# A change to a kernel

A Trainium2 kernel in Tile. Each change is traced through the code before it is run; then its result is given, and at the end why.

## The inputs

From the reference program:

~~~python
D_MODEL = 1024
BATCH = 1
SEQ = 512
DEPTH = 1
MEM_LEN = 256
POOL_WIDTH = D_MODEL // 2
POOL_WINDOWS = (2, 4, 8, 16)
POOL_GROUPS = len(POOL_WINDOWS)
POOL_GROUP_WIDTH = POOL_WIDTH // POOL_GROUPS
DIFF_HEADS = 4
DIFF_HEAD_DIM = 64
DIFF_V_DIM = 2 * DIFF_HEAD_DIM
Q_WIDTH = DIFF_HEADS * 2 * DIFF_HEAD_DIM
ATTN_WIDTH = DIFF_HEADS * DIFF_V_DIM
MIX_WIDTH = POOL_WIDTH + ATTN_WIDTH
IN_PROJ_WIDTH = POOL_WIDTH + 2 * Q_WIDTH + ATTN_WIDTH + MIX_WIDTH
Q_BLOCK = 128
ROPE_THETA = 10000.0
CROSS_HEADS = 4
CROSS_HEAD_DIM = D_MODEL // CROSS_HEADS
D_FF = 4 * D_MODEL
NORM_EPS = 1e-6
NEG_BIG = -1e30
kernel_name = "hybrid_pool_diffattn_gated_block"
_drawn_inputs = setup_inputs
def setup_inputs(seed: int = 0) -> dict:
    key = jax.random.key(seed)
    ks = jax.random.split(key, 24)
    f32 = jnp.float32
    def nrm(k, shape, scale):
        return jax.random.normal(k, shape, f32) * scale
    def gain(k, shape):
        return 1.0 + 0.02 * jax.random.normal(k, shape, f32)
    L = DEPTH
    return {
        "x": jax.random.normal(ks[0], (BATCH, SEQ, D_MODEL), f32),
        "mem": jax.random.normal(ks[1], (BATCH, MEM_LEN, D_MODEL), f32),
        "g_mix": gain(ks[2], (L, D_MODEL)),
        "w_in": nrm(ks[3], (L, D_MODEL, IN_PROJ_WIDTH), D_MODEL ** -0.5),
        "w_pool": nrm(ks[4], (L, POOL_GROUPS, POOL_GROUP_WIDTH, POOL_GROUP_WIDTH), POOL_GROUP_WIDTH ** -0.5),
        "pool_scale": gain(ks[5], (L, POOL_WIDTH)),
        "lambda_q1": nrm(ks[6], (L, DIFF_HEAD_DIM), 0.1),
        "lambda_k1": nrm(ks[7], (L, DIFF_HEAD_DIM), 0.1),
        "lambda_q2": nrm(ks[8], (L, DIFF_HEAD_DIM), 0.1),
        "lambda_k2": nrm(ks[9], (L, DIFF_HEAD_DIM), 0.1),
        "g_subln": gain(ks[10], (L, DIFF_V_DIM)),
        "w_out": nrm(ks[11], (L, MIX_WIDTH, D_MODEL), MIX_WIDTH ** -0.5),
        "g_cross": gain(ks[12], (L, D_MODEL)),
        "g_mem": gain(ks[13], (L, D_MODEL)),
        "w_cq": nrm(ks[14], (L, D_MODEL, D_MODEL), D_MODEL ** -0.5),
        "w_ckv": nrm(ks[15], (L, D_MODEL, 2 * D_MODEL), D_MODEL ** -0.5),
        "w_co": nrm(ks[16], (L, D_MODEL, D_MODEL), D_MODEL ** -0.5),
        "g_mlp": gain(ks[17], (L, D_MODEL)),
        "w_up": nrm(ks[18], (L, D_MODEL, D_FF), D_MODEL ** -0.5),
        "w_down": nrm(ks[19], (L, D_FF, D_MODEL), D_FF ** -0.5),
        "g_final": gain(ks[20], (D_MODEL,)),
    }
def setup_inputs(seed=0):
    import zlib
    import numpy as np
    out = dict(_drawn_inputs(seed))
    spreads = {}
    factors = {'g_mix': 4.334,
     'pool_scale': 8.0,
     'lambda_q1': 6.903,
     'lambda_k2': 8.0,
     'g_subln': 24.222,
     'g_cross': 8.0,
     'g_mem': 8.0,
     'g_mlp': 12.853,
     'g_final': 8.795}
    for name, (base, spread) in spreads.items():
        noise = np.random.default_rng([zlib.crc32(name.encode()), seed]).standard_normal(out[name].shape)
        drawn = base * np.exp(spread * noise) if base else spread * noise
        out[name] = jnp.asarray(drawn.astype(out[name].dtype))
    for name, factor in factors.items():
        out[name] = (out[name] * factor).astype(out[name].dtype)
    return out
~~~

## The kernel

This version passes the check below. Parts that the changes do not touch are left out, as marked.

~~~python
import heapq
import math
from contextlib import ExitStack, nullcontext
import numpy as np
import concourse.bass as bass
import concourse.tile as tile
from concourse import mybir
from concourse._compat import with_exitstack
F32 = mybir.dt.float32
F32R = mybir.dt.float32r
AF = mybir.ActivationFunctionType
ALU = mybir.AluOpType
AX = mybir.AxisListType
P = 128
T = 512
D = 1024
KC = D // P
NT = T // P
M = 256
MT = M // P
FF = 4096
NG = FF // (P * KC)
H = 4
EPS = 1e-6
LAM_INIT = 0.8 - 0.6 * math.exp(-0.3 * 0)
WINDOWS = (2, 4, 8, 16)
PAD = 16
START, SPACE, SOFTMAX, ATTEND, FINISH, POOLING = 20, 6, 15, 3, 6, 23
MEMIN, EARLY, LATE = 16, [4, 5, 6, 0, 1], [2, 7, 3]
WARM = 8
ON_POOL = (1, 3, 5, 7), (1, 3, 5)
STAT1, STATM, TURN = 16, 20, 5
RIGHT_START, RIGHT_SPACE = 12, 10
CO_ORDER = 0, 4, 1, 5, 2, 6, 3, 7
PARTS = "A11", "A12", "A21", "A22"
ORDER = "A11", "A12", "s1", "s2", "s3", "A22", "s4"
CHAIN_ORDER = "A11", "s3", "s2", "A12", "s1", "A22", "s4"
CHAIN_LIST = "A11", "s3", "s1", "s2", "A12", "A22", "s4"
FIRST_ORDER = "A11", "s1", "A12", "s2", "s3", "A22", "s4"
DOWN_ORDER = "A11", "s1", "s2", "A12", "s3", "s4", "A22"
PLAN = "k0 q0 q1 k1 q2 q3 g4 k2 g5 g6 k3 g7 u0 u1 u2 u3 g0 g1 g2 g3"
G_MIX, G_CROSS, G_MEM, G_MLP, PSCALE, GSUB, LAMS = 0, 8, 16, 24, 32, 36, 37
NG_COL = LAMS
NVEC = 4 * 64
COS, SIN, MASK, RCNT = 0, 512, 1024, 1536
NCST = RCNT + 4 * PAD
@with_exitstack
def block_kernel(ctx: ExitStack, tc: tile.TileContext, x0g, xT, memT, wv, wm, wst, wcq, wdn, wckv, wpool, vecs, csts, idn, gfin, out):
    nc = tc.nc
    ctx.enter_context(tc.manual_schedule(engines={mybir.EngineType.PE}))
    pool = ctx.enter_context(tc.tile_pool(name="sb", bufs=1))
    first, early = ExitStack(), ExitStack()
    stage = first.enter_context(tc.tile_pool(name="stage", bufs=1))
    apool = early.enter_context(tc.tile_pool(name="early", bufs=1))
    mid, late = {}, {}
    psum = ctx.enter_context(tc.tile_pool(name="ps", bufs=1, space=bass.MemoryType.PSUM))
    nc.scalar.add_instruction(
        mybir.InstLoadActFuncSet(
            name=nc.get_next_instruction_name(), act_func_set_id=6, ins=[], outs=[],
            engine=mybir.EngineType.Activation,
# ... lines 61 to 63 left out
    def nm(s):
        uid[0] += 1
        return f"{s}_{uid[0]}"
    EARLY_TAGS = ("at", "gate", "padu", "pad", "cst")
    STAGE_TAGS = ("tmp", "ss", "rstd", "rrow", "rscr", "ssm", "mrstd")
    LATE_TAGS = ("tmp", "mraw", "mhl", "sums", "few", "raws")
    MID_TAGS = ("mfac", "mraw")
    def sb(tag, shape, bufs, dt=F32):
        if tag in MID_TAGS and not late:
            return mid["pool"].tile(shape, dt, tag=tag, name=nm(tag), bufs=bufs)
        if tag in STAGE_TAGS and not late:
            return stage.tile(shape, dt, tag=tag, name=nm(tag), bufs=bufs)
        p = apool if tag in EARLY_TAGS else late["pool"] if tag in LATE_TAGS else pool
        return p.tile(shape, dt, tag=tag, name=nm(tag), bufs=bufs)
    def tmp(dt=F32):
        return sb("tmp", [P, T], 3 if late else 10, dt)
    def small(n=1):
        return sb("small", [P, 4], 24)[:, :n]
    def pair(tag, bufs):
        return sb(tag, [P, 2, T], bufs, F32R)
    def ps(tag, bufs):
        return psum.tile([P, T], F32, tag=tag, name=nm(tag), bufs=bufs)
    def acc():
        return ps("acc", 2)
    def f(ap):
        return ap.bitcast(F32)
    V = nc.vector
    G = nc.gpsimd
    WPOOL = ()
    ROPE_E, MERGE_E, MLO_E, ZLO_E = G, G, G, G
    S = nc.scalar
    def mm3(o, lh, ll, rh, rl, start, stop, free=False):
        nc.tensor.matmul(o, lh, rh, start=start, stop=False, skip_group_check=free)
        nc.tensor.matmul(o, lh, rl, start=False, stop=False, skip_group_check=free)
        nc.tensor.matmul(o, ll, rh, start=False, stop=stop, skip_group_check=free)
    def split(hi, lo, src, eng=V):
        S.copy(hi, src)
        eng.tensor_tensor(lo, src, f(hi), op=ALU.subtract)
    home = sb("vx", [P, 608], 1)
    vx = home[:, :NG_COL + T]
    vec = vx[:, :NG_COL]
    cst = sb("cst", [P, NCST], 1)
    FIRST = NG_COL + M
    nc.sync.dma_start(vx[:, :FIRST], x0g[:, :FIRST])
    cos_r = cst[:, COS:COS + T]
    sin_r = cst[:, SIN:SIN + T]
    mask = cst[:, MASK:MASK + T]
    ident = sb("ident", [P, P], 1)
    idle = tmp(mybir.dt.bfloat16)
    V.memset(idle, 0.0)
    warm = ps("acc", 2)
    for j in range(WARM):
        nc.tensor.matmul(warm, idle[:, :P], idle, start=j == 0, stop=j == WARM - 1)
    eps = home[:, 560:561]
    V.memset(eps, EPS)
    one_f = sb("onef", [P, P], 1)
    V.memset(one_f, 1.0)
    ones = sb("ones", [P, P], 1, F32R)
    V.tensor_copy(ones, one_f)
    blocks = []
    def add(src):
        blocks.append(src)
        return len(blocks) - 1
    raw, ready, made = {}, {}, set()
    def fetch(key, src, tag, bufs):
        if key not in raw:
            raw[key] = sb(tag, [P, D], bufs)
            nc.sync.dma_start(raw[key], src)
        return raw[key]
    def part(key, name):
        n = PARTS.index(name)
        if key[0] == "dn":
            return wdn[KC * key[1] + 2 * n + key[3]]
        return (wcq if key[0] == "cq" else wst)[4 * key[1] + n]
    def sibling(key, name):
        return key[:2] + (name,) + key[3:]
    def load(i):
        if i >= len(blocks):
            return
        key = blocks[i]
        if isinstance(key, tuple):
            name, n = key[2], 3 if key[0] == "cq" else 5
            if name in ("s1", "s3"):
                first, then = ("A22", "A21") if name == "s1" else ("A21", "A11")
                if key not in raw:
                    r = fetch(key, part(key, first), "mraw", n)
                    nc.gpsimd.dma_start(r, part(key, then), accum_op=ALU.add)
            elif name in PARTS:
                fetch(key, part(key, name), "mraw" if name == "A11" else "wraw", n if name == "A11" else 3)
        elif i < 2 and i not in raw:
            r = raw[i] = sb("wraw", [P, D], 3)
            nc.sync.dma_start(r[:, :T], blocks[i][:, :T])
            if i == 0:
                nc.sync.dma_start(vx[:, FIRST:], x0g[:, FIRST:])
            load_x(2 * i + 1)
            nc.sync.dma_start(r[:, T:], blocks[i][:, T:])
        else:
            fetch(i, blocks[i], "wraw", 3)
    def combined(key):
        if key[2] in ("s2", "s4"):
            r = raw[sibling(key, "s1")]
            if key[0] != "dn" or key[2] == "s2":
                V.tensor_tensor(r, r, raw[sibling(key, "A11" if key[2] == "s2" else "A12")], op=ALU.add)
            return r
        return raw[key]
    def prep(i):
        if i >= len(blocks) or i in made:
            return
        made.add(i)
        load(i)
        r = combined(blocks[i]) if isinstance(blocks[i], tuple) else raw[i]
        if i >= FIRST_UP and (i - FIRST_UP + 4) % 5 > 2:
            hi = sb("mhl", [P, D], 4, F32R)
            lo = sb("mhl", [P, D], 4, F32R)
        else:
            hi = sb("whi", [P, D], 3, F32R)
            lo = sb("wlo", [P, D], 3, F32R)
        if i == 0:
            V.tensor_copy(hi[:, :T], r[:, :T])
            V.tensor_tensor(lo[:, :T], r[:, :T], f(hi[:, :T]), op=ALU.subtract)
            split(hi[:, T:], lo[:, T:], r[:, T:])
        elif i == 1:
            for c in (slice(T), slice(T, D)):
                split(hi[:, c], lo[:, c], r[:, c])
        else:
            split(hi, lo, r, G if i in WPOOL else V)
        if isinstance(blocks[i], tuple) and blocks[i][0] == "dn" and blocks[i][2] == "s2":
            nc.gpsimd.dma_start(r, part(blocks[i], "A12"), accum_op=ALU.add)
        ready[i] = (hi, lo)
    def weights(i):
        far = 4 if i >= FIRST_UP else 0
        for j in range(i, i + 4 + far):
            if j < FIRST_CQ or (mid if j < FIRST_UP else late):
                load(j)
        for j in range(i, i + 3 + far // 4):
            if j < FIRST_CQ or (mid if j < FIRST_UP else late):
                prep(j)
        return ready.pop(i)
    def rsqrt(dst, ssum, scale, v, l, by=None):
        V.tensor_scalar(v, ssum, scale, EPS, op0=ALU.mult, op1=ALU.add)
        S.activation(l, ssum, AF.Ln, bias=eps, scale=scale)
        S.activation(dst, l, AF.Exp, scale=-0.5)
        S.activation(l, dst, AF.Square)
        V.scalar_tensor_tensor(l, l, -0.5, v, op0=ALU.mult, op1=ALU.mult)
        if by is not None:
            by(dst)
        V.scalar_tensor_tensor(dst, l, 1.5, dst, op0=ALU.add, op1=ALU.mult)
    def split_sq(sq, w, eng=V):
        hi = tmp(F32R)[:, :w]
        lo = tmp(F32R)[:, :w]
        split(hi, lo, sq, eng)
        return hi, lo
    def bcast_sum(o, hi, lo):
        nc.tensor.matmul(o, ones, hi, start=True, stop=False)
        nc.tensor.matmul(o, ones, lo, start=False, stop=True)
    def rstd_full(sp, scratch, w=T):
        o = ps("tr", 2)[:, :w]
        bcast_sum(o, *sp)
        r = sb("rstd", [P, w], 1) if w == T else sb("mrstd", [P, w], 1)[:, :w]
        rsqrt(r, o, 1.0 / D, scratch, tmp()[:, :w])
        return r
    def rstd_rows(sp, n):
        hi, lo = sp
        o = ps("tr", 2)
        for i in range(n):
            c = slice(i * P, (i + 1) * P)
            nc.tensor.matmul(o[:, 2 * i:2 * i + 2], hi[:, c], ones[:, :2], start=True, stop=False)
            nc.tensor.matmul(o[:, 2 * i:2 * i + 2], lo[:, c], ones[:, :2], start=False, stop=True)
        r = sb("rrow", [P, 16], 2)[:, :2 * n]
        rsqrt(r, o[:, :2 * n], 1.0 / D, sb("rscr", [P, 8], 4)[:, :2 * n], sb("rscr", [P, 8], 4)[:, :2 * n])
        return r
    def accumulate(ss, k, src, w=T):
        if k == 0:
            S.activation(ss, src, AF.Square)
        else:
            sq = tmp()[:, :w]
            S.activation(sq, src, AF.Square)
            V.tensor_tensor(ss, ss, sq, op=ALU.add)
    def scaled(hi, lo, src, g):
        S.activation(hi, src, AF.Copy, scale=g)
        V.scalar_tensor_tensor(lo, src, g, f(hi), op0=ALU.mult, op1=ALU.subtract)
    clock = [0]
    due = []
    def after(steps, fn, *args):
        heapq.heappush(due, (clock[0] + steps, uid[0], fn, args))
        uid[0] += 1
    def run_due():
        while due and due[0][0] <= clock[0]:
            _, _, fn, args = heapq.heappop(due)
            fn(*args)
    def tick(n=1):
        for _ in range(n):
            clock[0] += 1
            run_due()
    def flush():
        while due:
            clock[0] = max(clock[0], due[0][0])
            run_due()
    def tile_mm(o, w, rhs, ks=range(KC), first=True, last=True):
        ks = list(ks)
        for n, k in enumerate(ks):
            c = slice(k * P, (k + 1) * P)
            mm3(o, w[0][:, c], w[1][:, c], rhs[k][0], rhs[k][1],
                first and n == 0, last and n == len(ks) - 1)
            tick()
    WU, WQ, WK, WGATE, WOUT, WCO = 0, 4, 8, 12, 20, 28
    base = {"u": WU, "q": WQ, "k": WK, "g": WGATE}
    plan = [(e[0], int(e[1])) for e in
            PLAN.split()]
    where = {}
    for k in range(4):
        where["v", k] = add(wv[k])
    for kind, m in plan:
        where[kind, m] = add(wm[base[kind] + m])
    for m in range(KC):
        where["out", m] = add(wm[WOUT + m])
    for m in range(KC):
        where["mk", m] = add(wckv[m])
    for half in range(2):
        for k in range(4):
            where["mv", half, k] = add(wckv[KC + 4 * half + k])
    FIRST_CQ = len(blocks)
    for n in range(2):
# ... lines 287 to 290 left out
    FIRST_UP = len(blocks)
# ... lines 292 to 298 left out
    def W(*key):
        return weights(where[key])
# ... lines 301 to 303 left out
    st = {}
    def load_x(k):
        xr[k] = tmp()
        nc.sync.dma_start(xr[k], xT[:, k, :])
    def x_in(k):
        pr = pair("xg", 8)
        for c in (slice(M), slice(M, T)) if k == 0 else (slice(T),):
            scaled(pr[:, 0, c], pr[:, 1, c], xr[k][:, c], vec[:, G_MIX + k:G_MIX + k + 1])
        xg[k] = (pr[:, 0, :], pr[:, 1, :])
# ... lines 313 to 328 left out
        lam, lsum, gsub = few[:, :4], few[:, 4:8], few[:, 8:9]
# ... lines 330 to 338 left out
    def v_proj():
        o = [ps("sc", 3), ps("sc", 3), ps("sc", 3), ps("av", 1)]
        tbs = [slice(i * P, (i + 1) * P) for i in range(NT)]
        for b in range(4):
            wh, wl = W("v", b)
            for kk in range(2):
                k = 2 * b + kk
                if k not in xg:
                    x_in(k)
                c = slice(kk * T, (kk + 1) * T)
                for some in (range(2), range(2, NT)) if k == 0 else (range(NT),):
                    for i in some:
                        nc.tensor.matmul(o[i], xg[k][0][:, tbs[i]], wh[:, c], start=k == 0, stop=False)
                    for i in some:
                        nc.tensor.matmul(o[i], xg[k][1][:, tbs[i]], wh[:, c], start=False, stop=False)
                    for i in some:
                        nc.tensor.matmul(o[i], xg[k][0][:, tbs[i]], wl[:, c], start=False, stop=k == KC - 1)
                accumulate(ss, k, xr[k])
        sp = split_sq(ss, T)
        def stats():
            r = rstd_full(sp, ss)
            st["rstd"] = r
            rr = rstd_rows(sp, NT)
            V.tensor_tensor(cos_r, cos_r, r, op=ALU.mult)
            V.tensor_tensor(sin_r, sin_r, r, op=ALU.mult)
            vs = []
            for i in range(NT):
                vh = sb("vr", [P, T], 8, F32R)
                vl = sb("vr", [P, T], 8, F32R)
                scaled(vh, vl, o[i], rr[:, 2 * i:2 * i + 1])
                vs.append((vh, vl))
            st["v"] = vs
            lambdas()
        after(3, stats)
    def qk_proj(which, h):
        o = acc()
        tile_mm(o, W(which, h), xg)
        a, b = tmp(), tmp()
        for j in range(4):
            S.copy(b[32 * (j ^ 1):32 * (j ^ 1) + 32, :], o[32 * j:32 * j + 32, :])
        V.tensor_tensor(a, o, cos_r, op=ALU.mult)
        ROPE_E.tensor_tensor(b, b, sin_r, op=ALU.mult)
        nc.gpsimd.tensor_tensor(a, a, b, op=ALU.add)
        s = pair("s", 6)
        top, bot = slice(0, 64), slice(64, 128)
        S.copy(s[top, 0, :], a[top, :])
        V.tensor_tensor(s[bot, 0, :], a[top, :], f(s[top, 0, :]), op=ALU.subtract)
        S.copy(s[bot, 1, :], a[bot, :])
        V.tensor_tensor(s[top, 1, :], a[bot, :], f(s[bot, 1, :]), op=ALU.subtract)
        st[which, h] = s
        if which == "k":
            z = pair("s", 6)
            nc.sync.dma_start(f(z[top, :, :]), f(s[bot, :, :]))
            nc.sync.dma_start(f(z[bot, :, :]), f(s[top, :, :]))
            st["z", h] = z
    def scores(h, i):
        q, k, z = st["q", h], st["k", h], st["z", h]
        n = P * (i + 1)
        tb = slice(i * P, (i + 1) * P)
        es, sm = [], small(2)
        for c in range(2):
            o = ps("sc", 3)
            nc.tensor.matmul(o[:, :n], q[:, c, tb], k[:, c, :n], start=True, stop=False)
            nc.tensor.matmul(o[:, :n], q[:, c, tb], z[:, c, :n], start=False, stop=True)
            e, mn = tmp(), small()
            with tc.high_priority():
                V.tensor_tensor_reduce(e[:, :n], o[:, :n], mask[:, T - n:], -0.125, 3.0e38,
                                       ALU.add, ALU.min, mn)
                S.activation(e[:, :n], e[:, :n], AF.Exp, bias=mn, scale=-1.0, accum_out=sm[:, c:c + 1])
            es.append(e)
        V.reciprocal(sm, sm)
        V.tensor_tensor(sm[:, 1:2], sm[:, 1:2], st["lam"], op=ALU.mult)
        S.activation(es[1][:, :n], es[1][:, :n], AF.Copy, scale=sm[:, 1:2])
        V.scalar_tensor_tensor(es[0][:, :n], es[0][:, :n], sm[:, 0:1], es[1][:, :n],
                               op0=ALU.mult, op1=ALU.subtract)
        after(SOFTMAX, flip, h, i, es[0])
    def flip(h, i, a):
        if i == 0:
            st["at", h] = (sb("at", [P, NT, T], 2, F32R), sb("at", [P, NT, T], 2, F32R))
        at = st["at", h]
        n = P * (i + 1)
        tr = ps("tr", 2)
        for b in range(i + 1):
            nc.tensor.transpose(tr[:, b * P:(b + 1) * P], a[:, b * P:(b + 1) * P], ident)
        src = tr[:, :n].rearrange("p (b t) -> p b t", t=P)
        split(at[0][:, :i + 1, i * P:(i + 1) * P], at[1][:, :i + 1, i * P:(i + 1) * P], src)
        if i == NT - 1:
            after(ATTEND, attend, h)
    def attend(h):
        at = st["at", h]
        o = ps("av", 1)
        e = slice(h * P, (h + 1) * P)
        for b in range(NT):
            vh, vl = st["v"][b]
            mm3(o[:, b * P:], vh[:, e], vl[:, e], at[0][:, b, b * P:], at[1][:, b, b * P:],
                b == 0, b == NT - 1)
        sq = tmp()
        S.activation(sq, o, AF.Square)
        sp = split_sq(sq, T)
        def finish():
            s = ps("tr", 2)
            bcast_sum(s, *sp)
            y = tmp()
            rsqrt(y, s, 1.0 / P, sq, tmp(),
                  lambda r: V.scalar_tensor_tensor(r, o, st["gsub"], r, op0=ALU.mult, op1=ALU.mult))
            merge(4 + h, y)
        after(FINISH, finish)
    gate, mixed, pooled = {}, {}, {}
    def gate_proj(m):
        o = acc()
        tile_mm(o, W("g", m), xg)
        g = sb("gate", [P, T], 3)
        V.tensor_tensor(g, o, st["rstd"], op=ALU.mult)
        t = tmp()
        S.activation(t, g, AF.Abs)
        S.activation(t, t, AF.Exp, scale=-1.0)
        S.activation(t, t, AF.Ln, bias=one_f[:, 0:1])
        V.scalar_tensor_tensor(g, g, 0.0, t, op0=ALU.min, op1=ALU.subtract)
        S.activation(g, g, AF.Exp)
        gate[m] = g
        if m in pooled:
            merge(m, pooled[m])
    def merge(m, y):
        eng = MERGE_E if m < 4 else V
        eng.tensor_tensor(y, y, gate.pop(m), op=ALU.mult)
        pr = pair("mix", 8)
        split(pr[:, 0, :], pr[:, 1, :], y, MLO_E if m < 4 else V)
        mixed[m] = (pr[:, 0, :], pr[:, 1, :])
    def pool_weights():
        r = sb("wraw", [P, D], 3)[:, :T]
        nc.sync.dma_start(r, wpool)
        p = pair("s", 6)
        split(p[:, 0, :], p[:, 1, :], r)
        st["wp"] = p
    def u_proj(g):
        if g == 0:
            pool_weights()
        w = WINDOWS[g]
        o = acc()
        tile_mm(o, W("u", g), xg)
        u = sb("padu", [P, PAD + T], 2)
        V.memset(u[:, :PAD], 0.0)
        V.tensor_tensor(u[:, PAD:], o, st["rstd"], op=ALU.mult)
        cur, step = u, 1
        while step < w:
            nxt = sb("pad", [P, PAD + T], 2)
            V.memset(nxt[:, :PAD], 0.0)
            nc.gpsimd.tensor_tensor(nxt[:, PAD:], cur[:, PAD:], cur[:, PAD - step:PAD + T - step], op=ALU.add)
            cur, step = nxt, 2 * step
        z = tmp()
        V.scalar_tensor_tensor(z[:, PAD:], cur[:, 2 * PAD:], 1.0 / w, u[:, 2 * PAD:],
                               op0=ALU.mult, op1=ALU.subtract)
        V.tensor_tensor(z[:, :PAD], cur[:, PAD:2 * PAD], cst[:, RCNT + PAD * g:RCNT + PAD * (g + 1)], op=ALU.mult)
        V.tensor_tensor(z[:, :PAD], z[:, :PAD], u[:, PAD:2 * PAD], op=ALU.subtract)
        sp = split_sq(z, T, ZLO_E)
        after(POOLING, pool_mix, g, sp)
    def pool_mix(g, sp):
        y = ps("tr", 2)
        c = slice(g * P, (g + 1) * P)
        mm3(y, st["wp"][:, 0, c], st["wp"][:, 1, c], sp[0], sp[1], True, True)
        if g % 2 == 0:
            st["pooled"] = sb("s", [P, 2, T], 6)
        t = st["pooled"][:, g % 2, :]
        S.activation(t, y, AF.Copy, scale=vec[:, PSCALE + g:PSCALE + g + 1])
        pooled[g] = t
        if g in gate:
            merge(g, t)
    v_proj()
    tiles = {"q": lambda m: qk_proj("q", m), "k": lambda m: qk_proj("k", m), "g": gate_proj, "u": u_proj}
    for n, (kind, m) in enumerate(plan):
        if n == 2:
            for j in range(H * NT):
                after(START + SPACE * j, scores, j // NT, j % NT)
        tiles[kind](m)
    res = {}
    def residual(m, o):
        t = res[m]
        V.tensor_tensor(t, o, t, op=ALU.add)
    def projection(key, rhs, early, late, done, between=None, order=range(KC)):
        held = []
        for m in order[:3]:
            w = W(key, m)
            o = ps("sc", 3)
            tile_mm(o, w, rhs, early, True, False)
            held.append((o, w))
        if between:
            between()
        for m, (o, w) in zip(order, held):
            tile_mm(o, w, rhs, late, False, True)
            done(m, o)
        for m in order[3:]:
# ... lines 530 to 532 left out
    def mem_in():
        mg = {}
        sm = sb("ssm", [P, M], 1)
        for k2 in range(KC // 2):
            t = st["mem"][k2 // 2][:, k2 % 2 * T:(k2 % 2 + 1) * T]
            pr = pair("s", 6)
            for kk in range(2):
                k = 2 * k2 + kk
# ... lines 541 to 545 left out
        sp = split_sq(sm, M)
        def stats():
            st["mrstd"] = rstd_full(sp, sm, M)
            st["mrow"] = rstd_rows(sp, MT)
        after(STATM, stats)
    def mem_k(m):
        o = acc()[:, :M]
        tile_mm(o, W("mk", m), st["mg"])
        t = tmp()[:, :M]
        V.tensor_tensor(t, o, st["mrstd"], op=ALU.mult)
        if m % 2 == 0:
            st["mkp"] = pair("mix", 8)
        p, c = st["mkp"], slice((m % 2) * M, (m % 2 + 1) * M)
        split(p[:, 0, c], p[:, 1, c], t)
        st["mk", m] = (p[:, 0, c], p[:, 1, c])
# ... lines 561 to 576 left out
    A, B = slice(0, M), slice(M, T)
    class Right(dict):
        def __init__(self, col, tag, bufs, tag2, bufs2):
            super().__init__((n, {}) for n in ("B11", "T1", "B21", "B22", "T2", "T3", "T4"))
            self.col, self.pair, self.pair2 = col, (tag, bufs), (tag2, bufs2)
            self.kept, self.both, self.half, self.rest = {}, {}, None, []
        def parts(self, name, k, pr, c):
            self[name][k] = (pr[:, 0, c], pr[:, 1, c])
        def gain(self, m):
            return vec[:, self.col + m:self.col + m + 1]
        def add(self, m):
            k, t, g = m % 4, res[m], self.gain(m)
            pr = pair(*self.pair)
            if late:
                if m < 4:
                    self.both[k] = sb("raws", [P, 2, T], 4)
                x = self.both[k][:, 0, :] if m < 4 else tmp()
            else:
                x = tmp()
            if m < 4:
                S.activation(x, t, AF.Copy, scale=g)
                V.tensor_tensor(x[:, B], x[:, A], x[:, B], op=ALU.subtract)
                self.kept[k] = x[:, B]
                split(pr[:, 0, :], pr[:, 1, :], x)
                self.parts("B11", k, pr, A)
                self.parts("T1", k, pr, B)
                return
            S.activation(x, t, AF.Copy, scale=g)
            b12 = (self.both[k][:, 0, :] if late else tmp())[:, :M]
            S.activation(b12, res[k][:, B], AF.Copy, scale=self.gain(k))
            y = self.both[k][:, 1, :] if late else tmp()
            V.scalar_tensor_tensor(y[:, A], x[:, B], -1.0, self.kept[k], op0=ALU.mult, op1=ALU.subtract)
            V.tensor_tensor(y[:, B], x[:, B], b12, op=ALU.subtract)
            p2 = pair(*self.pair2)
            split(p2[:, 0, :], p2[:, 1, :], y)
            self.parts("T2", k, p2, A)
            self.parts("T3", k, p2, B)
            self.parts("B21", k, pr, A)
            self.parts("B22", k, pr, B)
            if m < KC - 1:
                self.finish(k, x, y, pr)
            else:
                self.rest.append((k, x, y, pr))
        def finish(self, k, x, y, pr):
            split(pr[:, 0, :], pr[:, 1, :], x)
            V.scalar_tensor_tensor(y[:, A], y[:, A], -1.0, x[:, A], op0=ALU.mult, op1=ALU.subtract)
            if k % 2 == 0:
                self.half = pair(*self.pair2)
            c = slice(k % 2 * M, k % 2 * M + M)
            split(self.half[:, 0, c], self.half[:, 1, c], y[:, A])
            self.parts("T4", k, self.half, c)
        def last(self):
            for r in self.rest:
                self.finish(*r)
    ss1 = sb("ss", [P, T], 1)
    rcross = Right(G_CROSS, "xg", 8, "mfac", 6)
    def done_out(m, o):
        residual(m, o)
        accumulate(ss1, m, res[m])
    middle = ExitStack()
    def settle():
        flush()
        sb("edge", [P, 48], 1)
        early.close()
        mid["pool"] = middle.enter_context(tc.tile_pool(name="mid", bufs=1))
        for m in range(KC):
            res[m] = sb("vr", [P, T], 8)
            nc.sync.dma_start(res[m], xT[:, m, :])
        st["mem"] = [sb("mraw", [P, D], 3) for _ in range(2)]
        for j, t in enumerate(st["mem"]):
            nc.sync.dma_start(t, memT[:, 4 * j:4 * j + 4, :])
        after(MEMIN, mem_in)
    projection("out", mixed, EARLY, LATE, done_out, settle)
    sp1 = split_sq(ss1, T)
    def stats1():
        r = rstd_rows(sp1, NT)
        st["r1"] = [r[:, 2 * i:2 * i + 1] for i in range(NT)]
        V.tensor_scalar(r, r, 1.0 / 16.0, None, op0=ALU.mult)
    after(STAT1, stats1)
    cross_o = {}
    def cross_scores(h, tag, bufs):
        es = []
        for j in range(NT // 2):
            o = ps(tag, bufs)
            for b in range(2):
                i = 2 * j + b
                tb = slice(i * P, (i + 1) * P)
                for c in range(2):
                    q, k = st["cq", 2 * h + c], st["mk", 2 * h + c]
                    mm3(o[:, b * M:(b + 1) * M], q[0][:, tb], q[1][:, tb], k[0], k[1], c == 0, c == 1)
            mx, sm = small(2), small(2)
            V.tensor_reduce(mx, o.rearrange("p (b m) -> p b m", b=2), axis=AX.X, op=ALU.max, negate=True)
            e = tmp()
            for b in range(2):
# ... lines 671 to 682 left out
            tr = ps("tr", 2)
# ... lines 684 to 708 left out
    mem_v(1)
    def seven(key, n, order, factors, finish, bank={}, homes={}):
        u, five = dict(homes), None
        def plus(new, o, old):
            if new not in u:
                u[new] = tmp()
            V.tensor_tensor(u[new], o, u[old], op=ALU.add)
# ... lines 716 to 744 left out
    def two(t):
        return t.rearrange("p (j t) -> p j t", j=2)
    RIGHT = {"A11": "B11", "s2": "T2", "s1": "T1", "s3": "T3", "A12": "B21", "A22": "T4", "s4": "B22"}
    def block_product(w, rhs, o, onto=False):
        for i in range(2):
            for k in range(4):
                e = slice((4 * i + k) * P, (4 * i + k + 1) * P)
                mm3(o[:, i * M:(i + 1) * M], w[0][:, e], w[1][:, e], *rhs[k],
                    not onto and i == 0 and k == 0, i == 1 and k == 3, True)
                if k % 2:
                    tick()
    def quads(tag, bufs, store, j0):
        x, y = ((pair(tag, bufs), pair(tag, bufs)) for _ in range(2))
        for i in range(2):
            store(j0 + i, (x[0][:, i, :], x[1][:, i, :]))
            store(j0 + 2 + i, (y[0][:, i, :], y[1][:, i, :]))
        return {c: (q[0][:, :, h], q[1][:, :, h])
                for c, q, h in (("11", x, A), ("12", x, B), ("21", y, A), ("22", y, B))}
    def cross_query(n):
        def store(m, p):
            st["cq", m] = p
        q = quads("s", 6, store, 4 * n)
        def finish(c, t, sign):
            hi, lo = q[c]
            t = two(t)
            if sign > 0:
                split(hi, lo, t)
            else:
                S.activation(hi, t, AF.Copy, scale=sign)
                V.scalar_tensor_tensor(lo, t, sign, f(hi), op0=ALU.mult, op1=ALU.subtract)
# ... lines 775 to 791 left out
    def done_co(m, o):
        with tc.high_priority() if m in CO_ORDER[-2:] else nullcontext():
            residual(m, o)
            right.add(m)
        if m == KC - 1:
            right.last()
    def renew():
        flush()
        middle.close()
        first.close()
        late["pool"] = ctx.enter_context(tc.tile_pool(name="late", bufs=1))
# ... lines 803 to 805 left out
    def square_sum(t, i, col):
        S.activation(tmp(), rows[t, i], AF.Square, accum_out=sums[:, col:col + 1])
    def turn(i, t):
        o = ps("tr", 2) if t % 2 else acc()
# ... lines 810 to 823 left out
    def gather(t, i, o, c=slice(T), minus=False):
        y, o, n = rows[t, i][:, c], o[:, c], (6 if minus else 2) * NT + t
        V.scalar_tensor_tensor(y, o, sums[:, n:n + 1], y, op0=ALU.mult, op1=ALU.add)
    gf = []
    few = {}
    def begin_norm(t, c):
        few[t] = sb("few", [P, 8], 4)
        V.tensor_scalar(few[t][:, 0:1], c, 1.0 / D, EPS, op0=ALU.mult, op1=ALU.add)
    def norm(t, c, by):
        x, v, l, r = (few[t][:, j:j + 1] for j in range(4))
        V.scalar_tensor_tensor(v, c, by, x, op0=ALU.mult, op1=ALU.add)
        S.activation(l, v, AF.Ln)
        S.activation(r, l, AF.Exp, scale=-0.5)
    def refine(t):
        _, v, l, r = (few[t][:, j:j + 1] for j in range(4))
        V.tensor_tensor(l, r, r, op=ALU.mult)
        V.scalar_tensor_tensor(l, l, -0.5, v, op0=ALU.mult, op1=ALU.mult)
        V.scalar_tensor_tensor(r, l, 1.5, r, op0=ALU.add, op1=ALU.mult)
    def scale(t, i, y, eng, queue=nc.sync):
        r = few[t][:, 3:4]
        if eng is S:
            S.activation(y, y, AF.Copy, scale=r)
        else:
            V.tensor_scalar(y, y, r, None, op0=ALU.mult)
        queue.dma_start(out[t * P:(t + 1) * P, i * T:(i + 1) * T], y)
    def chained(key, n, factors, finish, u, seven):
        x, y, w = ps("sc", 3), own[n % 2], ps("sc", 3)
        for name in CHAIN_ORDER:
# ... lines 852 to 869 left out
    def up_set(n, done):
        one, both = sb("raws", [P, 2, T], 4), sb("raws", [P, 2, T], 4)
        home = {"11": one[:, 0, :], "21": one[:, 1, :], "12": both[:, 0, :], "22": both[:, 1, :]}
        def finish(c, t, sign):
            S.activation(home[c], t, AF.Relu, scale=sign)
            S.activation(home[c], home[c], AF.Square)
            if c == "21":
                done("1", one)
            elif c == "12":
                done("2", both)
# ... lines 880 to 888 left out
    def flat(t):
        return t.rearrange("p a t -> p (a t)")
    def factor(fac, name, t):
        hi, lo = (flat(pair("xg", 8)) for _ in range(2))
        split(hi, lo, flat(t))
        fac[name] = hi, lo
    def down_part(o, f, t, b, wt, first, h=slice(0, T)):
        for kk in range(2):
            e = slice(kk * T + h.start, kk * T + h.stop)
            c = slice((2 * b + kk) * M + t * P, (2 * b + kk) * M + (t + 1) * P)
            mm3(o[:, h], f[0][:, c], f[1][:, c], wt[0][:, e], wt[1][:, e], first and b + kk == 0, b + kk == 2, True)
        if h.start == 0:
            tick()
    ADDS = {"s1": ("22",), "s2": ("12",), "A12": ("11",), "s3": ("22",), "s4": ("12",), "A22": ("21",)}
    def begin(t, i):
        begin_norm(t, col(3 * NT + 2 * t + i))
    def early_step(t, i):
        square_sum(t, i, 3 * NT + 2 * t + i)
        if not i:
            begin(t, i)
        G.tensor_tensor(rows[t, i], rows[t, i], gf[0][:, i * T:(i + 1) * T], op=ALU.mult)
    def col(n):
        return sums[:, n:n + 1]
    def onto(t, c, o, to):
        V.scalar_tensor_tensor(to[:, c], rows[t, 1][:, c], col(NT + t), o[:, c], op0=ALU.mult, op1=ALU.add)
    def finale(fac, z, apart):
        f4, fl = fac[RIGHT["s4"]], fac[RIGHT["A22"]]
        junk = sb("mraw", [P, D], 5)
        g0, g1 = gf[0][:, :T], gf[0][:, T:]
        byd = 1.0 / D
        def squares(src, c, n):
            S.activation(junk[:, c], src, AF.Square, accum_out=col(n))
        def product(z_, name, f, t, o, ws, cs):
            for b in range(2):
                if len(ws) == b:
                    ws.append(W("dn", NG - 1, name, b))
            for c in cs:
                for b in range(2):
                    down_part(o, f, t, b, ws[b], z_, c)
# ... lines 928 to 971 left out
        x, z = ([ps(tag, n) for _ in range(2)] for tag, n in (("tr", 2), ("sc", 3)))
# ... lines 973 to 984 left out
                apart = ps("tr", 2)
# ... lines 986 to 1010 left out
    for g in range(NG):
        fac, raws = {}, {}
        def even(c, t):
            raws["1" + c] = t
            if c == "1":
                factor(fac, "B11", t)
            else:
                V.tensor_tensor(raws["11"], raws["11"], t, op=ALU.subtract)
                factor(fac, "T1", raws["11"])
        def odd(c, t):
            raws["2" + c] = t
            if c == "1":
                factor(fac, "B21", t)
            else:
                with tc.high_priority():
                    V.scalar_tensor_tensor(raws["11"], t, -1.0, raws["11"], op0=ALU.mult, op1=ALU.subtract)
                    factor(fac, "T2", raws["11"])
        up_set(2 * g, even)
        up_set(2 * g + 1, odd)
        if g == NG - 1:
            gf.append(flat(sb("mix", [P, 2, T], 8)))
            nc.sync.dma_start(gf[0], gfin)
        down(g, fac, raws)
    flush()
def _mtiles(w):
    k, n = w.shape
    return w.reshape(k // P, P, n // P, P).transpose(2, 1, 0, 3).reshape(n // P, P, k)
def _ntiles(w):
    k, n = w.shape
    return (w.reshape(k // (2 * P), 2, P, n // T, T).transpose(3, 0, 2, 1, 4)
            .reshape(-1, P, 2 * T))
def _constants():
    c = np.zeros((P, NCST), np.float32)
    e = -np.arange(0, 64, 2, dtype=np.float32) / np.float32(64)
    inv = (10000.0 ** e.astype(np.float64)).astype(np.float32)
    ang = np.arange(T, dtype=np.float32)[:, None] * inv[None, :]
    cos, sin = np.cos(ang).T, np.sin(ang).T
    for j in range(4):
        c[32 * j:32 * j + 32, COS:COS + T] = cos
        c[32 * j:32 * j + 32, SIN:SIN + T] = sin if j % 2 else -sin
    q, k = np.arange(P)[:, None], np.arange(P)[None, :]
    c[:, MASK + T - P:MASK + T] = np.where(k > q, np.float32(-1e30), np.float32(0))
    for g, w in enumerate(WINDOWS):
        cnt = np.minimum(np.arange(PAD) + 1, w).astype(np.float32)
        c[:, RCNT + PAD * g:RCNT + PAD * (g + 1)] = np.float32(1) / cnt
    return c
def _layout(i):
    w_in = i["w_in"][0]
    col = lambda a: a.reshape(-1, P).T
    wm = np.concatenate(
        [_mtiles(w_in[:, :1536]), _mtiles(w_in[:, 2048:]), _mtiles(i["w_out"][0]),
         _mtiles(i["w_co"][0])])
    wst = (i["w_up"][0].reshape(2, 4, P, NG, 2, 2, 2, P).transpose(3, 4, 5, 0, 2, 6, 1, 7)
           .reshape(NG * 8, P, D))
    wcq = (i["w_cq"][0].reshape(2, 4, P, 2, 2, 2, P).transpose(3, 4, 0, 2, 5, 1, 6)
           .reshape(8, P, D))
    wdn = (i["w_down"][0].reshape(NG, 4, 2, P, 2, T).transpose(0, 4, 1, 3, 2, 5)
           .reshape(NG * KC, P, D))
    wckv = np.concatenate([_mtiles(i["w_ckv"][0][:, :D]), _ntiles(i["w_ckv"][0][:, D:])])
    lams = np.concatenate([i[n][0] for n in ("lambda_q1", "lambda_k1", "lambda_q2", "lambda_k2")])
    xT = i["x"][0].reshape(T, KC, P).transpose(2, 1, 0)
    gains = [col(i[n]) for n in ("g_mix", "g_cross", "g_mem", "g_mlp", "pool_scale", "g_subln")]
    return {
        "x0g": np.concatenate(gains + [xT[:, 0, :]], axis=1),
        "xT": xT,
        "memT": i["mem"][0].reshape(M, KC, P).transpose(2, 1, 0),
        "wv": _ntiles(w_in[:, 1536:2048]),
        "wm": wm,
        "wst": wst,
        "wcq": wcq,
        "wdn": wdn,
        "wckv": wckv,
        "wpool": i["w_pool"][0].transpose(1, 0, 2).reshape(P, T),
        "vecs": np.broadcast_to(lams, (P, NVEC)),
        "csts": _constants(),
        "idn": np.eye(P, dtype=np.float32),
        "gfin": np.broadcast_to(i["g_final"], (P, D)),
    }
def kernel(**inputs):
# ... lines 1090 to 1094 left out
    args = [nc.dram_tensor(n, a.shape, mybir.dt.from_np(a.dtype), kind="ExternalInput").ap()
            for n, a in arrays.items()]
    args.append(nc.dram_tensor("out", (T, D), F32, kind="ExternalOutput").ap())
# ... lines 1098 to 1102 left out
~~~

## The check

Each version is built for the chip and then run in the instruction-level simulator with its race detector on. The run must end, and the outputs must be finite and agree with the reference within bounds. A version can fail by a data race, a semaphore race, a deadlock, NaN or inf, wrong values, a read of memory that it has not written, or a refusal by the build. The simulator fills memory that was never written with NaN and refuses most reads of bytes that still belong to an earlier tile. Tile gives a tile its slot at its first write; tiles of one tag take their slots in the order in which the code first writes them, while other ready work may be reordered; a deadlock over slots is found when the kernel is built.

## Change 1, to the kernel above

~~~diff
--- before.py
+++ after.py
@@ -26,6 +26,7 @@
 WINDOWS = (2, 4, 8, 16)
 PAD = 16
 START, SPACE, SOFTMAX, ATTEND, FINISH, POOLING = 20, 6, 15, 3, 6, 23
+PREP, ROTATED, SUMMED = 2, 7, 2
 MEMIN, EARLY, LATE = 16, [4, 5, 6, 0, 1], [2, 7, 3]
 WARM = 8
 ON_POOL = (1, 3, 5, 7), (1, 3, 5)
@@ -90,7 +91,7 @@
     V = nc.vector
     G = nc.gpsimd
     WPOOL = ()
-    ROPE_E, MERGE_E, MLO_E, ZLO_E = G, G, G, G
+    MERGE_E, MLO_E, ZLO_E = G, G, G
     S = nc.scalar
     def mm3(o, lh, ll, rh, rl, start, stop, free=False):
         nc.tensor.matmul(o, lh, rh, start=start, stop=False, skip_group_check=free)
@@ -98,6 +99,10 @@
         nc.tensor.matmul(o, ll, rh, start=False, stop=stop, skip_group_check=free)
     def split(hi, lo, src, eng=V):
         S.copy(hi, src)
+        eng.tensor_tensor(lo, src, f(hi), op=ALU.subtract)
+    def parts_of(hi, lo, src, wait, eng=V):
+        S.copy(hi, src)
+        yield wait
         eng.tensor_tensor(lo, src, f(hi), op=ALU.subtract)
     home = sb("vx", [P, 608], 1)
     vx = home[:, :NG_COL + T]
@@ -185,6 +190,8 @@
         elif i == 1:
             for c in (slice(T), slice(T, D)):
                 split(hi[:, c], lo[:, c], r[:, c])
+        elif 4 <= i < 4 + len(plan):
+            chain(parts_of(hi, lo, r, PREP))
         else:
             split(hi, lo, r, G if i in WPOOL else V)
         if isinstance(blocks[i], tuple) and blocks[i][0] == "dn" and blocks[i][2] == "s2":
@@ -251,6 +258,10 @@
         while due and due[0][0] <= clock[0]:
             _, _, fn, args = heapq.heappop(due)
             fn(*args)
+    def chain(steps):
+        n = next(steps, None)
+        if n is not None:
+            after(n, chain, steps)
     def tick(n=1):
         for _ in range(n):
             clock[0] += 1
@@ -373,19 +384,22 @@
     def qk_proj(which, h):
         o = acc()
         tile_mm(o, W(which, h), xg)
+        chain(rotate(which, h, o))
+    def rotate(which, h, o):
         a, b = tmp(), tmp()
-        for j in range(4):
-            S.copy(b[32 * (j ^ 1):32 * (j ^ 1) + 32, :], o[32 * j:32 * j + 32, :])
+        V.tensor_tensor(b, o, sin_r, op=ALU.mult)
         V.tensor_tensor(a, o, cos_r, op=ALU.mult)
-        ROPE_E.tensor_tensor(b, b, sin_r, op=ALU.mult)
-        nc.gpsimd.tensor_tensor(a, a, b, op=ALU.add)
+        for j in range(2):
+            nc.gpsimd.dma_start(a[j::2, :], b[1 - j::2, :], accum_op=ALU.add)
+        yield ROTATED
         s = pair("s", 6)
+        st[which, h] = s
         top, bot = slice(0, 64), slice(64, 128)
         S.copy(s[top, 0, :], a[top, :])
+        S.copy(s[bot, 1, :], a[bot, :])
+        yield 1
         V.tensor_tensor(s[bot, 0, :], a[top, :], f(s[top, 0, :]), op=ALU.subtract)
-        S.copy(s[bot, 1, :], a[bot, :])
         V.tensor_tensor(s[top, 1, :], a[bot, :], f(s[bot, 1, :]), op=ALU.subtract)
-        st[which, h] = s
         if which == "k":
             z = pair("s", 6)
             nc.sync.dma_start(f(z[top, :, :]), f(s[bot, :, :]))
@@ -395,35 +409,39 @@
         q, k, z = st["q", h], st["k", h], st["z", h]
         n = P * (i + 1)
         tb = slice(i * P, (i + 1) * P)
-        es, sm = [], small(2)
+        e2, mn, sm = sb("mix", [P, 2, T], 8), [], small(2)
+        es = [e2[:, c, :n] for c in range(2)]
         for c in range(2):
             o = ps("sc", 3)
             nc.tensor.matmul(o[:, :n], q[:, c, tb], k[:, c, :n], start=True, stop=False)
             nc.tensor.matmul(o[:, :n], q[:, c, tb], z[:, c, :n], start=False, stop=True)
-            e, mn = tmp(), small()
-            with tc.high_priority():
-                V.tensor_tensor_reduce(e[:, :n], o[:, :n], mask[:, T - n:], -0.125, 3.0e38,
-                                       ALU.add, ALU.min, mn)
-                S.activation(e[:, :n], e[:, :n], AF.Exp, bias=mn, scale=-1.0, accum_out=sm[:, c:c + 1])
-            es.append(e)
+            mn.append(small())
+            V.tensor_tensor_reduce(es[c], o[:, :n], mask[:, T - n:], -0.125, 3.0e38, ALU.add, ALU.min, mn[c])
+        yield 1
+        for c in range(2):
+            S.activation(es[c], es[c], AF.Exp, bias=mn[c], scale=-1.0, accum_out=sm[:, c:c + 1])
+        yield SUMMED
         V.reciprocal(sm, sm)
         V.tensor_tensor(sm[:, 1:2], sm[:, 1:2], st["lam"], op=ALU.mult)
-        S.activation(es[1][:, :n], es[1][:, :n], AF.Copy, scale=sm[:, 1:2])
-        V.scalar_tensor_tensor(es[0][:, :n], es[0][:, :n], sm[:, 0:1], es[1][:, :n],
-                               op0=ALU.mult, op1=ALU.subtract)
-        after(SOFTMAX, flip, h, i, es[0])
-    def flip(h, i, a):
+        yield 1
+        S.activation(es[1], es[1], AF.Copy, scale=sm[:, 1:2])
+        yield 1
+        V.scalar_tensor_tensor(es[0], es[0], sm[:, 0:1], es[1], op0=ALU.mult, op1=ALU.subtract)
+        yield SOFTMAX - SUMMED - 3
         if i == 0:
             st["at", h] = (sb("at", [P, NT, T], 2, F32R), sb("at", [P, NT, T], 2, F32R))
         at = st["at", h]
-        n = P * (i + 1)
         tr = ps("tr", 2)
         for b in range(i + 1):
-            nc.tensor.transpose(tr[:, b * P:(b + 1) * P], a[:, b * P:(b + 1) * P], ident)
+            nc.tensor.transpose(tr[:, b * P:(b + 1) * P], es[0][:, b * P:(b + 1) * P], ident)
         src = tr[:, :n].rearrange("p (b t) -> p b t", t=P)
-        split(at[0][:, :i + 1, i * P:(i + 1) * P], at[1][:, :i + 1, i * P:(i + 1) * P], src)
+        hi, lo = (x[:, :i + 1, i * P:(i + 1) * P] for x in at)
+        S.copy(hi, src)
+        yield 1
+        V.tensor_tensor(lo, src, f(hi), op=ALU.subtract)
         if i == NT - 1:
-            after(ATTEND, attend, h)
+            yield ATTEND - 1
+            yield from attend(h)
     def attend(h):
         at = st["at", h]
         o = ps("av", 1)
@@ -432,50 +450,70 @@
             vh, vl = st["v"][b]
             mm3(o[:, b * P:], vh[:, e], vl[:, e], at[0][:, b, b * P:], at[1][:, b, b * P:],
                 b == 0, b == NT - 1)
-        sq = tmp()
+        sq, hi, lo = tmp(), tmp(F32R), tmp(F32R)
         S.activation(sq, o, AF.Square)
-        sp = split_sq(sq, T)
-        def finish():
-            s = ps("tr", 2)
-            bcast_sum(s, *sp)
-            y = tmp()
-            rsqrt(y, s, 1.0 / P, sq, tmp(),
-                  lambda r: V.scalar_tensor_tensor(r, o, st["gsub"], r, op0=ALU.mult, op1=ALU.mult))
-            merge(4 + h, y)
-        after(FINISH, finish)
+        S.copy(hi, sq)
+        yield 2
+        V.tensor_tensor(lo, sq, f(hi), op=ALU.subtract)
+        yield FINISH - 2
+        s = ps("tr", 2)
+        bcast_sum(s, hi, lo)
+        y, l = tmp(), tmp()
+        V.tensor_scalar(sq, s, 1.0 / P, EPS, op0=ALU.mult, op1=ALU.add)
+        S.activation(l, s, AF.Ln, bias=eps, scale=1.0 / P)
+        S.activation(y, l, AF.Exp, scale=-0.5)
+        S.activation(l, y, AF.Square)
+        yield 2
+        V.scalar_tensor_tensor(l, l, -0.5, sq, op0=ALU.mult, op1=ALU.mult)
+        V.scalar_tensor_tensor(y, o, st["gsub"], y, op0=ALU.mult, op1=ALU.mult)
+        V.scalar_tensor_tensor(y, l, 1.5, y, op0=ALU.add, op1=ALU.mult)
+        yield 1
+        yield from merge(4 + h, y)
     gate, mixed, pooled = {}, {}, {}
     def gate_proj(m):
         o = acc()
         tile_mm(o, W("g", m), xg)
-        g = sb("gate", [P, T], 3)
+        chain(gating(m, o))
+    def gating(m, o):
+        g, t = sb("gate", [P, T], 3), tmp()
         V.tensor_tensor(g, o, st["rstd"], op=ALU.mult)
-        t = tmp()
+        yield 1
         S.activation(t, g, AF.Abs)
         S.activation(t, t, AF.Exp, scale=-1.0)
         S.activation(t, t, AF.Ln, bias=one_f[:, 0:1])
+        yield 2
         V.scalar_tensor_tensor(g, g, 0.0, t, op0=ALU.min, op1=ALU.subtract)
+        yield 1
         S.activation(g, g, AF.Exp)
         gate[m] = g
         if m in pooled:
-            merge(m, pooled[m])
+            yield 1
+            yield from merge(m, pooled[m])
     def merge(m, y):
         eng = MERGE_E if m < 4 else V
         eng.tensor_tensor(y, y, gate.pop(m), op=ALU.mult)
+        yield 2 if m < 4 else 1
         pr = pair("mix", 8)
-        split(pr[:, 0, :], pr[:, 1, :], y, MLO_E if m < 4 else V)
-        mixed[m] = (pr[:, 0, :], pr[:, 1, :])
+        hi, lo = pr[:, 0, :], pr[:, 1, :]
+        S.copy(hi, y)
+        yield 1
+        (MLO_E if m < 4 else V).tensor_tensor(lo, y, f(hi), op=ALU.subtract)
+        mixed[m] = (hi, lo)
     def pool_weights():
         r = sb("wraw", [P, D], 3)[:, :T]
         nc.sync.dma_start(r, wpool)
         p = pair("s", 6)
-        split(p[:, 0, :], p[:, 1, :], r)
         st["wp"] = p
+        yield 5
+        yield from parts_of(p[:, 0, :], p[:, 1, :], r, 1)
     def u_proj(g):
         if g == 0:
-            pool_weights()
-        w = WINDOWS[g]
+            chain(pool_weights())
         o = acc()
         tile_mm(o, W("u", g), xg)
+        chain(pooling(g, o))
+    def pooling(g, o):
+        w = WINDOWS[g]
         u = sb("padu", [P, PAD + T], 2)
         V.memset(u[:, :PAD], 0.0)
         V.tensor_tensor(u[:, PAD:], o, st["rstd"], op=ALU.mult)
@@ -485,30 +523,38 @@
             V.memset(nxt[:, :PAD], 0.0)
             nc.gpsimd.tensor_tensor(nxt[:, PAD:], cur[:, PAD:], cur[:, PAD - step:PAD + T - step], op=ALU.add)
             cur, step = nxt, 2 * step
+            yield 2
         z = tmp()
         V.scalar_tensor_tensor(z[:, PAD:], cur[:, 2 * PAD:], 1.0 / w, u[:, 2 * PAD:],
                                op0=ALU.mult, op1=ALU.subtract)
         V.tensor_tensor(z[:, :PAD], cur[:, PAD:2 * PAD], cst[:, RCNT + PAD * g:RCNT + PAD * (g + 1)], op=ALU.mult)
         V.tensor_tensor(z[:, :PAD], z[:, :PAD], u[:, PAD:2 * PAD], op=ALU.subtract)
-        sp = split_sq(z, T, ZLO_E)
-        after(POOLING, pool_mix, g, sp)
-    def pool_mix(g, sp):
+        yield 1
+        hi, lo = tmp(F32R), tmp(F32R)
+        S.copy(hi, z)
+        yield 1
+        ZLO_E.tensor_tensor(lo, z, f(hi), op=ALU.subtract)
+        yield POOLING - 2 - 2 * (g + 1)
         y = ps("tr", 2)
         c = slice(g * P, (g + 1) * P)
-        mm3(y, st["wp"][:, 0, c], st["wp"][:, 1, c], sp[0], sp[1], True, True)
+        mm3(y, st["wp"][:, 0, c], st["wp"][:, 1, c], hi, lo, True, True)
         if g % 2 == 0:
             st["pooled"] = sb("s", [P, 2, T], 6)
         t = st["pooled"][:, g % 2, :]
         S.activation(t, y, AF.Copy, scale=vec[:, PSCALE + g:PSCALE + g + 1])
         pooled[g] = t
         if g in gate:
-            merge(g, t)
+            yield 1
+            yield from merge(g, t)
     v_proj()
+    e = mybir.EngineType
+    ordered = ExitStack()
+    ordered.enter_context(tc.manual_schedule(engines={e.PE, e.DVE, e.Activation, e.Pool}))
     tiles = {"q": lambda m: qk_proj("q", m), "k": lambda m: qk_proj("k", m), "g": gate_proj, "u": u_proj}
     for n, (kind, m) in enumerate(plan):
         if n == 2:
             for j in range(H * NT):
-                after(START + SPACE * j, scores, j // NT, j % NT)
+                after(START + SPACE * j, lambda j: chain(scores(j // NT, j % NT)), j)
         tiles[kind](m)
     res = {}
     def residual(m, o):
@@ -636,6 +682,7 @@
     middle = ExitStack()
     def settle():
         flush()
+        ordered.close()
         sb("edge", [P, 48], 1)
         early.close()
         mid["pool"] = middle.enter_context(tc.tile_pool(name="mid", bufs=1))
@@ -1045,9 +1092,9 @@
     inv = (10000.0 ** e.astype(np.float64)).astype(np.float32)
     ang = np.arange(T, dtype=np.float32)[:, None] * inv[None, :]
     cos, sin = np.cos(ang).T, np.sin(ang).T
-    for j in range(4):
-        c[32 * j:32 * j + 32, COS:COS + T] = cos
-        c[32 * j:32 * j + 32, SIN:SIN + T] = sin if j % 2 else -sin
+    for j in range(2):
+        c[j::2, COS:COS + T] = np.tile(cos, (2, 1))
+        c[j::2, SIN:SIN + T] = np.tile(-sin if j else sin, (2, 1))
     q, k = np.arange(P)[:, None], np.arange(P)[None, :]
     c[:, MASK + T - P:MASK + T] = np.where(k > q, np.float32(-1e30), np.float32(0))
     for g, w in enumerate(WINDOWS):
@@ -1057,8 +1104,9 @@
 def _layout(i):
     w_in = i["w_in"][0]
     col = lambda a: a.reshape(-1, P).T
+    qk = w_in[:, 512:1536].reshape(D, 16, 2, 32).swapaxes(2, 3).reshape(D, 1024)
     wm = np.concatenate(
-        [_mtiles(w_in[:, :1536]), _mtiles(w_in[:, 2048:]), _mtiles(i["w_out"][0]),
+        [_mtiles(w_in[:, :512]), _mtiles(qk), _mtiles(w_in[:, 2048:]), _mtiles(i["w_out"][0]),
          _mtiles(i["w_co"][0])])
     wst = (i["w_up"][0].reshape(2, 4, P, NG, 2, 2, 2, P).transpose(3, 4, 5, 0, 2, 6, 1, 7)
            .reshape(NG * 8, P, D))
~~~

### Trace

1. The hunks, in order.
 - New constants PREP, ROTATED, SUMMED.
 - ROPE_E is removed.
 - `parts_of` splits with a yield between the S copy and the subtract.
 - `prep` uses `chain(parts_of(hi, lo, r, PREP))` for blocks 4 to 23 (tags whi, wlo).
 - `chain` re-queues a generator through `after`.
 - `qk_proj`/`rotate`: two V multiplies and two accumulating DMAs on stride-2 partitions replace the copies and Pool operations (tags tmp, s).
 - `scores` becomes a generator that absorbs `flip`; its exponentials move from tmp to tag mix.
 - `attend`, `gating`, `merge`, `pool_weights` and `pooling` become generators.
 - Manual order covers PE, DVE, Activation and Pool from after `v_proj()` until `settle`.
 - `_constants` and `_layout` interleave the rope rows and the q/k columns.

2. Rope arithmetic. `reshape(D, 16, 2, 32).swapaxes(2, 3)` puts half h of frequency r at column 2r+h of each 64-group. `c[j::2, ...] = np.tile(cos, (2, 1))` fills 64 rows from 32, so row 2r+j has frequency r mod 32, matching. b holds +x1·sin on even rows and -x2·sin on odd rows. `a[j::2, :]` gains `b[1 - j::2, :]`: even rows become x1·cos - x2·sin, odd rows x2·cos + x1·sin. q and k get the same permutation, so their dot products are unchanged. Tile counts are 4+8+8, so WGATE=12 and WOUT=20 still hold.

3. Is the DMA operand legal? The stride of 2 sits in dim 0, while the Trainium skill's DMA page warns about whole-partition steps in non-leading dims. Accumulation is issued from gpsimd, which that page requires. The two destinations are disjoint rows, and each row is named once.

4. When does the clock move? `clock = [0]`; only `tick` advances it during projections, and within the plan `tile_mm` calls it after each `mm3`. The printed `v_proj` issues its matmuls directly and never calls `tick`, so the clock is 0 throughout it and `after(3, stats)` is due at 3. Then k0 ends at 8, q0 at 16, q1 at 24, and the last plan entry, g3, at 160.

5. Deferred weight halves, middle trip first. Block indices: v is 0..3, k0 is 4, q0 is 5, q1 is 6. `weights(i)` runs `prep(j)` for j in i..i+2. The weights of q2 (block 8) are requested at clock 32, which also preps block 10, g4. Its hi copy is issued at 32 and its subtract at 34; PE reads it from 48. That order is right. Last trip: u/g blocks are prepared two projections ahead, so 16 ticks against PREP=2.

6. First trip. `W("v", 2)` preps 2, 3 and 4. For block 4, `4 <= i < 4 + len(plan)` is true, so `chain(parts_of(...))` emits `S.copy(hi, src)` and pushes the remainder as `after(2, ...)` at clock 0, due at clock 2. `W("v", 3)` preps block 5 likewise, also due at 2. Does anything drain `due` before k0? `run_due` is called from `tick` and `flush` only; the printed v_proj has neither, and `W` and `prep` call neither.

7. Next `qk_proj("k", 0)` calls `tile_mm(o, W(which, h), xg)`. `weights(4)` finds 4 in `made`, so `prep(4)` returns at once, and `ready.pop(4)` hands over (hi, lo). At k=0, `mm3` emits `nc.tensor.matmul(o, ll, rh, ...)` with `ll = w[1][:, 0:128]`, at clock 0. Then `tick` makes the clock 1 and nothing is due. At k=1 `mm3` reads `w[1][:, 128:256]`. Only the next tick, clock 2, emits `eng.tensor_tensor(lo, src, f(hi), ...)`. So two matmuls read block 4's lo tile before any instruction has written it under that name.

8. Could dependency tracking repair this? Dependencies follow traced order: a write traced after a read becomes write-after-read, never the producer of that read. So k0's first `mm3` cannot pass behind the later V instruction either. The lo tile has tag wlo with 3 slots, and block 4 is the fifth use, so the bytes under it last belonged to an earlier v block's lo. The read hits a tile with no data of its own. Before the change, `split` emitted the subtract inside `prep`, ahead of the matmuls.

9. Block 5 has the same delay but is first read at clock 8, after its write at 2. Only k0 is hit.

10. Slots under the four-engine order: tag s. k0, z0, q0, q1, k1, z1 fill its 6 slots by clock 40. q2's copy at 47 waits on Activation for scores(0,3) on PE at 54. Those matmuls need sc slots freed by scores(0,2)'s reductions, issued on V at 48 ahead of q2's subtract because its heap id is smaller. PE therefore advances. p at 101 waits for scores(2,3) at 102, which goes through in the same way.

11. Tag at: flip(1,0) and attend(0) both fall at 75, flip first. Its S copy waits for attend(0)'s matmuls; the PE transposes ahead of them write tr only, so there is no cycle. Tag tmp peaks at about 9 of 10 near clock 127. Tag mix holds about three e2 tiles plus at most a few mixed pairs while scores run, below 8. Gates peak at 3 of 3, with g4 freed by V at 84 before g7 at 96.

12. Names: gate 4 is set at 60 and merged at 84; gate 7 is set at 100 and merged at 156. pooled 0 is set at 127 and gate 0 at 140, so exactly one side starts that merge. `st["wp"]` is written by 102 and read at 127.

13. Left out in part: lambdas, mem_in, projection, seven and the rest. None sits between `W("v", 2)` and k0's first matmul in a way that the printed v_proj shows to tick.

14. Weighing: the rope change and the slot order hold up. The certain fault, on every schedule, is k0's first two `mm3` calls reading block 4's lo ahead of its write. A read of unwritten or stale tile bytes is expected first. Less likely, the build finds the read without a slot and reports it as a refusal or a deadlock, or NaN is what surfaces.

Verdict before the run: it reads memory that it has not written, or goes out of bounds (chance of passing: 5 in 100).

### Result

The version deadlocked.

~~~text
DeadlockException: Deadlock detected!
Tile wraw_652_1921 (needed by I-1922, InstDMACopy from kernel.py::136) is waiting for a slot of tag 'wraw' of pool 'sb' (bufs=3); all of that tag's slots are held by wraw_619_1782, wraw_627_1810, wraw_633_1835.
Tile whi_628_1812 (needed by I-1814, InstTensorCopy from kernel.py::101) is waiting for a slot of tag 'whi' of pool 'sb' (bufs=3); all of that tag's slots are held by whi_584_1676, whi_604_1737, whi_620_1784.
Tile mraw_815_2700 (needed by I-2701, InstDMACopy from kernel.py::136) is waiting for a slot of tag 'mraw' of pool 'mid' (bufs=3); all of that tag's slots are held by mraw_646_1879, mraw_647_1880, mraw_809_2659.
If the tiles on a line above must be live at the same time, raise bufs= for their tag or give some of them another tag.
  line 1146, in kernel: with tile.TileContext(nc, schedule_with_timeline_sim=True) as tc:
~~~

## Trying a fix

whi_628 is wanted by the copy on line 101, in `split`: block 27, prepared by `W("out", 1)` at clock 165. Its three holders are blocks 24 to 26, which `projection` keeps until their LATE matmuls. Those read mixed[3]. g3 ends at 160, its gate is set at 164, the product follows at 165 and the `S.copy` into mixed[3] at 167. Change 1 orders Activation until `settle`, so that copy stands behind block 27's. wraw_652 waits on wraw_619, block 27's source; the mraw line is likely a consequence. The order must end before `projection` holds weights; delaying single preps would complicate `ready.pop`. A second fault, found in step 7, is mended too: block 4's subtract must precede k0, so block 4 is split at once.

~~~diff
--- before.py
+++ after.py
@@ -191,5 +191,5 @@
             for c in (slice(T), slice(T, D)):
                 split(hi[:, c], lo[:, c], r[:, c])
-        elif 4 <= i < 4 + len(plan):
+        elif 4 < i < 4 + len(plan):
             chain(parts_of(hi, lo, r, PREP))
         else:
@@ -683,5 +683,4 @@
     def settle():
         flush()
-        ordered.close()
         sb("edge", [P, 48], 1)
         early.close()
@@ -694,4 +693,5 @@
             nc.sync.dma_start(t, memT[:, 4 * j:4 * j + 4, :])
         after(MEMIN, mem_in)
+    ordered.close()
     projection("out", mixed, EARLY, LATE, done_out, settle)
     sp1 = split_sq(ss1, T)
~~~

Block 27's copy may now wait while Activation serves mixed[3], so the LATE matmuls run and release whi. PE stays ordered by the outer context, and the plan keeps its four-engine order. Block 4's lo is written before k0 reads it; block 5 still has until clock 8. No tile or byte is added. The remaining risk is a fault that the build stop hid, chiefly in the strided accumulating DMAs or in left-out lines. Chance of passing: 80 in 100.

The patched version passed the check.

The pass bears out that the engine order kept into the out projection closed the cycle. The patch frees V, Activation and Pool together; it is the order of the code's `S.copy` lines that singles out Activation. It does not test the block 4 line alone, and the patched version was not run on a chip. The patch cures the fault. It gives up the engine order for the plan's tail and block 4's delayed subtract. "The order must end before `projection` holds weights" is false: preparing blocks 27 and 28 after `settle`'s flush would also break the cycle.

## Why change 1 failed

The rule comes from the code's `manual_schedule`, together with slots held until their last use: an instruction that waits for a slot stops everything issued later on its ordered engine, so the work that frees the slot may not depend on any of it. Before the change only PE was in manual order in the plan and the out projection, and `gate_proj` issued the copy into mixed[3] at once, at clock 160, ahead of block 27's copy. The change both put Activation in order and moved the copy into mixed[3] behind block 27's.

The second fault has its own rule: in straight code, a write traced after a read never produces what that read takes. The immediate `split` in `prep` protected block 4.

On a chip. The build stops while the instructions are being ordered, so no program exists and nothing reaches a chip.

The trace in hindsight. Step 10, "Slots under the four-engine order: tag s", with step 11 tested s, at, tmp, mix and gate but never whi or wlo, and step 5 took its "Last trip" at the u/g blocks. It was assumed that weight tiles turn over as in the plan. `held.append((o, w))`, three whi slots and the preparation of i to i+2 show a fourth tile wanted while three are held. Step 14's "the slot order hold up" is therefore false.

Steps 6 to 8 read the code correctly: block 4's lo is traced after two `mm3` reads. The message does not name it, and what the check would say of it alone was not run. The patched version splits block 4 at once.

Step 11 also miscounts: attend(0) falls at 54+15+3 = 72, not 75, and after flip(0,3) at 69. The step 12 merges of gates 4 and 7 are then at 81 and 153, not 84 and 156, and the release of g4 in step 11 is at 81 too.

To carry over. When a change puts another engine in manual order, check each instruction on it that may wait for a slot, prefetches among them: whether the instruction that frees the slot depends on work issued later on that same engine. Include the tiles that a loop holds across a callback, at the end of the ordered region. When a write is delayed, check also that something advances the clock before the first read.
